# A change to a kernel

A Trainium2 kernel in raw Bass. Each change is traced through the code before it is run; then its result is given, and at the end why.

## The inputs

From the reference program:

~~~python
D_MODEL = 1024
BATCH = 1
SEQ = 512
DEPTH = 1
CHUNK = 64
EPS = 1e-6
N_BRANCH = 2
CONV_DIM = D_MODEL
CONV_WIDTH = 3
SSM_EXPAND = 2
D_SSM = SSM_EXPAND * D_MODEL
SSM_HEAD_DIM = 64
SSM_HEADS = D_SSM // SSM_HEAD_DIM
SSM_GROUPS = 8
SSM_STATE = 128
SSM_CONV_WIDTH = 4
SSM_CONV_DIM = D_SSM + 2 * SSM_GROUPS * SSM_STATE
DT_MIN = 1e-3
DT_MAX = 1e-1
D_FF = 4 * D_MODEL
N_MOD = 6
GRID_W = 64
CTX_LEN = 256
N_MIXERS = 3
D_FF_2 = 4 * D_MODEL
N_DIRS = 2
GLA_HEADS = 4
GLA_DK = D_MODEL // 2
GLA_DV = D_MODEL
GLA_HK = GLA_DK // GLA_HEADS
GLA_HV = GLA_DV // GLA_HEADS
GLA_IN = 2 * GLA_DK + 2 * GLA_DV
GLA_GATE_RANK = 16
GLA_TAU = 16.0
GLA_CHUNK = 64
MLSTM_HEADS = 4
MLSTM_INNER = 2 * D_MODEL
MLSTM_HD = MLSTM_INNER // MLSTM_HEADS
MLSTM_QKV_BLOCK = 4
MLSTM_N_BLOCKS = MLSTM_INNER // MLSTM_QKV_BLOCK
MLSTM_CONV = 4
MLSTM_CHUNK = 64
POOL_WINDOWS = (2, 4, 8, 16)
POOL_GROUP = D_MODEL // len(POOL_WINDOWS)
_drawn_inputs = setup_inputs
def setup_inputs(seed=0):
    out = dict(first_inputs(seed))
    for name, value in second_inputs(seed + 1).items():
        if name != "x":
            out[name + "_2"] = value
    return out
def setup_inputs(seed=0):
    import zlib
    import numpy as np
    out = dict(_drawn_inputs(seed))
    spreads = {}
    factors = {'ssm_conv_b': 8.0,
     'd_skip': 6.867,
     'ssm_norm_w': 3.193,
     'c_ctx_2': 3.812,
     'ada_b_2': 3.274,
     'norm1_g_2': 6.783,
     'norm2_g_2': 19.283,
     'gla_b_a_2': 5.661,
     'gla_g_head_2': 8.0,
     'final_g_2': 7.805}
    for name, (base, spread) in spreads.items():
        noise = np.random.default_rng([zlib.crc32(name.encode()), seed]).standard_normal(out[name].shape)
        drawn = base * np.exp(spread * noise) if base else spread * noise
        out[name] = jnp.asarray(drawn.astype(out[name].dtype))
    for name, factor in factors.items():
        out[name] = (out[name] * factor).astype(out[name].dtype)
    return out
~~~

## The kernel

This version passes the check below. Parts that the changes do not touch are left out, as marked.

~~~python
import concourse.bass as bass
from concourse import mybir
from contextlib import ExitStack
P = 128
D = 1024
T = 512
TC = 256
TA = T + TC
KT = D // P
SSM_GROUPS = 8
HEADS = 32
CH = 128
NCH = T // CH
NGLA = 4
GV = 256
GC = 64
TAU = 16.0
# ... lines 18 to 67 left out
GCON = [("reset_f", TA), ("reset_b", TA), ("mask_f", 128), ("mask_b", 128)]
# ... lines 69 to 73 left out
def build(nc, xT, ctxT, units, w_dt, w_a1, w_a2, ada1, ada2, params, consts, gconsts, outT):
# ... lines 75 to 78 left out
    with ctx:
        base = (nc.sbuf_base + 31) // 32 * 32
        end = nc.sbuf_usable_end // 32 * 32
        class Region:
            def __init__(self, start, size):
                self.at, self.end = start, start + size
            def take(self, name, shape, dt=f32):
                n = 4
                for s in shape[1:]:
                    n *= s
                t = nc.alloc_sbuf_tensor_at(name, shape, dt, offset=self.at)
                self.at += (n + 31) // 32 * 32
                assert self.at <= self.end, (name, self.at, self.end)
# ... lines 92 to 105 stand in the diff
        wraw = rings.take("wraw", [P, RAW, KT * P])
        whi = rings.take("whi", [P, SLOTS, KT * P], f32r)
        wlo = rings.take("wlo", [P, SLOTS, KT * P], f32r)
        RU = rings.end
        ureg = Region(RU, 32768)
        uhi = ureg.take("uhi", [P, KT, T], f32r)
        ulo = ureg.take("ulo", [P, KT, T], f32r)
        RV = ureg.end
        vreg = Region(RV, 65536)
        vhi = vreg.take("vhi", [P, 16, T], f32r)
        vlo = vreg.take("vlo", [P, 16, T], f32r)
        RM = vreg.end
        mreg = Region(RM, 16384)
# ... lines 119 to 121 left out
        x0 = Region(RM, 16384).take("x0", [P, KT, T])
        NT = Region(end - 10240, 10240)
# ... lines 124 to 126 left out
        dtr = Region(RV, 40960)
# ... lines 128 to 132 left out
        sr = Region(RT, WORK)
# ... lines 134 to 147 left out
        v14 = Region(RV + 14 * 2048, 4096)
        slabs = [nc.alloc_sbuf_tensor_at(f"slab{i}", [P, 2 * D], f32, offset=at) for i, at in
                 enumerate([RU + 8192 * i for i in range(4)] + [RV + 40960 + 8192 * i for i in range(3)] + [YS])]
        macc = nc.alloc_sbuf_tensor_at("macc", [P, 2 * D], f32, offset=ES)
        xdt = v14.take("xdt", [P, 2, 256])
        xend = v14.take("xend", [P, 2, 256])
        v14l = Region(RV + 32768 + 14 * 2048, 4096)
# ... lines 155 to 157 left out
        cr = Region(RT, WORK)
# ... lines 159 to 166 left out
        mr = Region(CT, end - CT)
        r1 = mr.take("r1", [P, T])
        hq = mr.take("hq", [P, 2, T])
        gv = Region(RV, 65536)
        kf = gv.take("kf", [P, NGLA, TA])
        qf = gv.take("qf", [P, NGLA, T])
        rf = gv.take("rf", [P, KT, T])
        VT = gv.at
        vt = gv.take("vt", [P, TA // P, D])
        az = gv.take("az", [P, TA])
        wa = Region(VT, 12288)
        wa1 = wa.take("wa1", [P, KT * P])
        wa1h = wa.take("wa1h", [P, KT * P], f32r)
        wa1l = wa.take("wa1l", [P, KT * P], f32r)
        gu = Region(RM, 16384)
        uch = gu.take("uch", [P, KT, TC], f32r)
# ... lines 183 to 190 stand in the diff
        GT = gt.at
        zz = gt.take("zz", [P, TA])
# ... lines 193 to 199 stand in the diff
        psum = [ctx.enter_context(nc.psum_tensor(f"bank{i}", [P, T], f32)) for i in range(8)]
        ident = con[:, CCOL["ident"]:CCOL["ident"] + 128]
        ones = con[:, CCOL["ones"]:CCOL["ones"] + 128]
        last_row = con[:, CCOL["last_row"]:CCOL["last_row"] + 128]
        causal_add = con[:, CCOL["causal_add"]:CCOL["causal_add"] + 128]
# ... lines 205 to 212 left out
        sgs = Region(RV + 8 * 2048, 16384).take("sgs", [P, KT, T])
        w_loaded = [sem(f"w_loaded{i}") for i in range(RAW)]
        w_hi = sem("w_hi")
        w_split = sem("w_split")
        unit_done = sem("unit_done")
        bank_free = [sem(f"bank_free{i}") for i in range(4)]
        in_ld = sem("in_ld"); slab_ld = [sem(f"slab_ld{i}") for i in range(8)]
        x_ld = sem("x_ld")
        def wait(eng, s, v):
            if isinstance(v, int) and v <= 0:
                return
            eng.wait_ge(s, v)
# ... lines 225 to 241 left out
        def hi_part(act, at, quads):
            act.wait_ge(w_loaded[at % RAW], (quads * 2 + at // RAW + 1) * 16)
            wait(act, unit_done, quads * 4 + at - AHEAD)
# ... lines 245 to 258 left out
        def split_products(pe, out, hi, lo, rhs_hi, rhs_lo, first, last, tiles_ready=None):
            for k in range(KT):
# ... lines 261 to 263 left out
                pe.matmul(out, wh, rhs_hi(k), start=first and k == 0, stop=False)
                pe.matmul(out, wh, rhs_lo(k), start=False, stop=False)
                mm = pe.matmul(out, wl, rhs_hi(k), start=False, stop=last and k == KT - 1)
            return mm
        def pe_unit(pe, ph, it, k, rhs_hi, rhs_lo, out_i=None, first=True, last=True, tiles_ready=None):
# ... lines 269 to 272 left out
            if first:
                wait(pe, bank_free[b], it * p["per"][b] + p["used"][b] + p["banks"][:out_i].count(b))
            s = (p["u0"] + k) % SLOTS
            mm = split_products(pe, psum[b][:], whi[:, s, :], wlo[:, s, :], rhs_hi, rhs_lo, first, last, tiles_ready)
            mm.then_inc(unit_done, 1)
        def pe_first_units(pe, ph, norm, units=2, extra=None):
            p = PH[ph]
            outs = [extra] if extra is not None else []
            for u in range(units):
                b, s = p["banks"][u], (p["u0"] + u) % SLOTS
                pe.wait_ge(w_split, p["u0"] + u + 1)
                wait(pe, bank_free[b], p["used"][b])
                outs.append((psum[b], whi[:, s, :], wlo[:, s, :], unit_done))
            for k in range(KT):
                norm.ready(pe, k + 1)
                for out, hi, lo, done in outs:
# ... lines 289 to 291 left out
                    mm = pe.matmul(out[:], wl, u_h(k), start=False, stop=k == KT - 1)
                    if k == KT - 1:
                        mm.then_inc(done, 1)
# ... lines 295 to 298 left out
        norm_sem = {s: sem(f"norm_{s}") for s in ("sq", "added", "summed", "rs", "t", "hi", "u")}
        class Norm:
# ... lines 301 to 310 left out
            def act(self, act, between=lambda: None, first=0, x_ready=lambda act, j: None):
# ... lines 312 to 315 left out
                wait(act, norm_sem["u"], self.all)
# ... lines 317 to 319 left out
            def root(self, act, mean):
# ... lines 321 to 323 left out
                act.activation(self.rs[:, :n], self.rs[:, :n], ACT.Exp, scale=-0.5).then_inc(norm_sem["rs"], 1)
# ... lines 325 to 349 left out
            def dve(self, dve, rs_ready=None, gain=None):
                n = self.n
                dve.wait_ge(norm_sem["rs"], self.one + 1 if rs_ready is None else rs_ready)
                if self.hi is None:
                    for j in range(KT):
                        dve.scalar_tensor_tensor(self.x(j), self.x(j), self.gain(j), self.rs[:, :n],
                                                 ALU.mult, ALU.mult).then_inc(norm_sem["u"], 1)
# ... lines 357 to 373 left out
        def double_square(act, f, j, half=None):
            act.wait_ge(norm_sem["added"], f.adds + j * 2)
            act.activation(nsq[:, 0, :], f.x(j), ACT.Square).then_inc(norm_sem["sq"], 1)
            act.activation(nsq[:, 1, :], f.x(j), ACT.Square, scale=f.gain(j)).then_inc(norm_sem["sq"], 1)
        def double_act(act, f, g):
# ... lines 379 to 382 left out
            act.activation(g.rs[:], g.rs[:], ACT.Exp, scale=-0.5).then_inc(norm_sem["rs"], 1)
            act.activation(f.rs[:], f.rs[:], ACT.Exp, scale=-0.5).then_inc(norm_sem["rs"], 1)
            g.modulate(act)
        def double_pool(pool, f):
            for j in range(KT - 1):
                for i in range(2):
# ... lines 389 to 391 left out
                    else:
                        pool.tensor_tensor(nt[:, i, :], nt[:, i, :], nsq[:, i, :], ALU.add).then_inc(norm_sem["added"], 1)
# ... lines 394 to 409 left out
        S = {n: sem(n) for n in ("cact", "mod_ps", "mod_acc", "dw_ld", "dw_hi", "dw_lo", "dt_ps", "dt_e", "dt_w", "dt_ln", "dt_ac", "dt_ea", "scr_st", "dt_tp", "dt_tok", "dt_last", "dt_lastd", "dt_done", "dt_nega", "pad0", "cv_a", "cv_d", "cv_s", "y_skip", "z_s", "e_ld0", "e_ld1", "e_ld2", "e_ld3", "e_seg", "e_exp", "eac_ld", "pe_a", "dt_dec", "m_rdy", "pe_b", "b_dve", "f_y", "f_sq", "f_pe", "f_ln", "f_rs", "f_n", "f_hi", "f_fin")}
        def pe_a(pe, g, par_, c):
            pe.wait_ge(S["cv_s"], 4 * g + 4)
            if c == 0:
                wait(pe, S["b_dve"], 4 * g)
            b = psum[4 + c % 2]
            wait(pe, S["m_rdy"], 4 * g + c - 1)
# ... lines 417 to 421 left out
        def pe_b(pe, g, par_, c):
            pe.wait_ge(S["m_rdy"], 4 * g + c + 1)
            wait(pe, S["b_dve"], 4 * g + c)
            if c == 0:
                wait(pe, S["f_ln"], g)
            s = slice(c * CH, (c + 1) * CH)
            for h in range(4):
                mm = pe.matmul(psum[6][(h % 2) * 64:(h % 2) * 64 + 64, (h // 2) * CH:(h // 2 + 1) * CH],
                               xdt[:, c % 2, h * 64:(h + 1) * 64], es[:, c, h, :], start=True, stop=True)
            if c > 0:
                for q in range(2):
                    mm = pe.matmul(psum[6][:, 256 + q * CH:256 + (q + 1) * CH], st[:, q * 128:(q + 1) * 128],
                                   bc[:, par_, 1, s], start=True, stop=True)
            if c < NCH - 1:
                mm = pe.matmul(psum[7][:, 0:256], bT[:, c % 2, :], xend[:, c % 2, :], start=True, stop=True)
            mm.then_inc(S["pe_b"], 1)
        def pe_n(pe, g):
            pe.wait_ge(S["f_sq"], g + 1)
            wait(pe, S["b_dve"], 4 * g + 4)
            for q in range(2):
                mm = pe.matmul(psum[6][:], ones, sqs[:, q, :], start=q == 0, stop=q == 1)
            mm.then_inc(S["f_pe"], 1)
# ... lines 444 to 459 left out
        def act_conv(act, g, par_, k, it, ph, ku):
            wait_unit(act, ph, it, ku)
            dst = conv_dst(par_, k)
            if k >= 2:
                wait(act, S["pe_a"], 4 * g)
                wait(act, S["y_skip"], g)
            wait(act, S["cv_d"], 4 * g + k - 1)
# ... lines 467 to 476 left out
        def act_slot(act, k, g, par_, prev, it, ph, ku, here):
            if 1 <= k <= 3 and here:
                act_silu(act, g, par_, k - 1)
            if k == 4 and here:
                act_silu(act, g, par_, 3)
                act.wait_ge(S["e_seg"], 4 * g + NCH - 1)
                act.activation(es[:, :NCH - 1], es[:, :NCH - 1], ACT.Exp).then_inc(S["e_exp"], 1)
            if here and k < 4:
                act_conv(act, g, par_, k, it, ph, ku)
            if here and k >= 4:
                wait_unit(act, ph, it, ku)
                wait(act, S["f_y"], g)
# ... lines 489 to 493 left out
            if k == 5 and here:
                act.wait_ge(S["e_seg"], 4 * g + NCH)
                act.activation(es[:, NCH - 1], es[:, NCH - 1], ACT.Exp).then_inc(S["e_exp"], 1)
            if k == 5 and prev:
# ... lines 498 to 500 left out
                act.activation(srs[:], srs[:], ACT.Exp, scale=-0.5).then_inc(S["f_rs"], 1)
                act.wait_ge(S["f_n"], g)
                act.activation(vhi[:, bass.ds(2 * g - 2, 2), :], ys[:, 1 - par_, :, :], ACT.Copy).then_inc(S["f_hi"], 1)
        def dve_taps(dve, g, par_, k):
            dve.wait_ge(S["cv_a"], 4 * g + k + 1)
            dst = conv_dst(par_, k)
            for tap in range(3):
                last = dve.scalar_tensor_tensor(dst, pads[:, k % 2, tap:tap + T], pcd("ssm_w", 32 * tap + 4 * g + k),
# ... lines 509 to 514 left out
        def dve_a(dve, g, c):
            dve.wait_ge(S["pe_a"], 4 * g + c + 1)
            wait(dve, S["pe_b"], 4 * g + c - 1)
# ... lines 518 to 528 left out
        def dve_b(dve, g, par_, c):
# ... lines 530 to 541 left out
            elif c < NCH - 1:
# ... lines 543 to 545 left out
                dve.tensor_tensor(st[:], st[:], psum[7][:, 0:256], ALU.add)
            dve.drain().then_inc(S["b_dve"], 1)
        def dve_slot(dve, k, g, par_, prev, here):
            if prev:
# ... lines 550 to 557 left out
                if k == 4:
                    dve_b(dve, g - 1, q, 3)
                    dve.wait_ge(S["z_s"], 2 * g)
                    dve.tensor_tensor(ys[:, q, :, :], ys[:, q, :, :], zs[:], ALU.mult).then_inc(S["f_y"], 1)
            if here and k < 4:
                dve_taps(dve, g, par_, k)
            if k == 5:
                if here:
                    dve.wait_ge(S["cv_s"], 4 * g + 4)
                    for q in range(2):
                        last = dve.tensor_scalar(ys[:, par_, q, :], xs[:, q, :], pcd("d_skip", 2 * g + q), None, ALU.mult)
# ... lines 569 to 571 left out
                if prev:
                    q_ = 1 - par_
                    dve.wait_ge(S["f_rs"], g)
                    for q in range(2):
                        dve.scalar_tensor_tensor(ys[:, q_, q, :], ys[:, q_, q, :], pcd("ssm_norm", 2 * g - 2 + q),
                                                 srs[:], ALU.mult, ALU.mult)
# ... lines 578 to 584 left out
        def pool_group(pool, g):
            def load(c):
                wait(pool, S["pe_b"], 4 * g - 4 + c + 1)
# ... lines 588 to 590 left out
            def exponents(c):
                pool.wait_ge(S[f"e_ld{c}"], 16 * g + 16)
                pool.tensor_tensor(es[:, c, :, :], es[:, c, :, :],
                                   causal_add.unsqueeze(1).to_broadcast([P, 4, CH]), ALU.add)
                pool.drain()
                pool.tensor_tensor(es[:, c, :, :], es[:, c, :, :],
                                   acT[:, c, bass.ds(4 * g, 4)].unsqueeze(2).to_broadcast([P, 4, CH]),
# ... lines 598 to 606 left out
            wait(pool, S["b_dve"], 4 * g)
# ... lines 608 to 617 left out
        N2 = {n: sem(n) for n in ("x2_ld", "cc_a", "cc_x", "cc_y", "cc_h", "cc_l", "cg_a", "co_d", "mh", "ml", "wo_d", "ada_ld0", "ada_ld1", "ada_ld2", "ada_ld3", "ada_used", "ada_read", "ada_mod", "r_h", "r_l", "dn_d", "out_st")}
        norm_g = Norm(2, 2, x_tile, T, lambda j: g1s[:, 24 + j:25 + j], lambda j: mod[:, 48 + j:49 + j],
                      u_h, u_l, psum[5], rs=mg[:, 0, :])
        norm_c = Norm(4, 3, lambda j: xc[:, j, :], TC, lambda j: g1s[:, 16 + j:17 + j], lambda j: mod[:, 96 + j:97 + j],
                      lambda j: uch[:, j, :], lambda j: ucl[:, j, :], psum[7])
# ... lines 623 to 629 stand in the diff
            return [psum[b] for b in (((4, 5), (6, 7))[d] if h == 0 else (2, 3))]
        def v_h(k):
            return vhi[:, k, :]
        def v_l(k):
            return vlo[:, k, :]
        def ada_load(pool, laps, src, col0, ks, steps):
            def step(it):
                for n, k in enumerate(ks):
                    wait(pool, N2["ada_used"], it * len(ks) + (laps - 1) * ARING + n + 1)
# ... lines 639 to 641 left out
        def ada_piece(dve, laps, it, ks, n, accs):
            k, per = ks[n], len(ks) // ARING
            dve.wait_ge(N2[f"ada_ld{n % ARING}"], it * (16 * per) + (laps + n // ARING + 1) * 16)
            for ccol, acc0 in accs:
                acc = aacc[:, bass.ds(it * 512 + acc0, 512)]
                w, c = aring[:, n % ARING, :], c_act[:, ccol + k:ccol + k + 1]
                if k == 0:
                    last = dve.tensor_scalar(acc, w, c, None, ALU.mult)
                else:
                    last = dve.scalar_tensor_tensor(acc, w, c, acc, ALU.mult, ALU.add)
            last.then_inc(N2["ada_used"], 1)
            dve.drain()
        def ada_pe(pe, n):
            pe.wait_ge(N2["ada_used"], ADA_PIECES[n - 1])
            wait(pe, N2["ada_mod"], n - 1)
            for j in range(32):
                mm = pe.matmul(psum[7][:, 256 + j:257 + j], aacc[:, j * P:(j + 1) * P], ones[:, 0:1], start=True, stop=True)
            mm.then_inc(N2["ada_read"], 1)
        def ada_dve(dve, n, parts):
            dve.wait_ge(N2["ada_read"], n)
            for dst, src, count, bias in parts:
                dve.tensor_tensor(mod[:, dst:dst + count], psum[7][:, 256 + src:256 + src + count],
                                  par[:, bias:bias + count], ALU.add)
            dve.drain().then_inc(N2["ada_mod"], 1)
        def mlp_up_act(act, ph, done):
            def step(it):
                for k in range(4):
# ... lines 669 to 672 left out
                    wait(act, N2["r_l"], it * 4 + done + k - 1)
# ... lines 674 to 690 left out
        def mlp_down_pe(pe, ph, done, **peel):
            def step(it):
                for k in range(4):
                    half = k % 2
                    pe.wait_ge(N2["r_l"], done + 8 + 8 * half)
                    pe_unit(pe, ph, it, k, lambda t: v_h(t + 8 * half), lambda t: v_l(t + 8 * half), out_i=k // 2,
                            first=half == 0, last=half == 1)
            run(pe, 4, step, **peel)
        def mlp_down_dve(dve, ph, half_b, gate, peel_last=False, beside=lambda it, k: None, **peel):
            def step(it):
                for k in range(4):
# ... lines 702 to 712 left out
                    else:
                        x = xr[:, at, :].rearrange("p a t -> p (a t)")
                        dve.tensor_tensor(m, m, bank(ph, o)[:], ALU.add)
                        dve.drain().then_inc(freed(ph, o), 1)
                        dve.scalar_tensor_tensor(x, m, mod[:, bass.ds(it * 2 + gate + o, 1)], x, ALU.mult, ALU.add)
                        dve.drain().then_inc(N2["dn_d"], 1)
            run(dve, 4, step, peel_last, **peel)
        def out_hi(act, ph, square, before=lambda: None):
# ... lines 721 to 733 left out
            for j in (6, 7):
                square(j, j % 2)
        def only_hi(act, ph, peel_last=False):
            p = PH[ph]
            def step(it):
# ... lines 739 to 748 stand in the diff
            if h > 0:
                pe.wait_ge(G["ktc"], n)
            b4, b5 = prep_banks(h, d)
            w, a = wa2c[32 * d:32 * d + 16, :], az[32 * d:32 * d + 16, :]
            pe.matmul(b4[:], w, a[:, TC:], start=True, stop=True)
            pe.matmul(b5[:, :TC], w, a[:, :TC], start=True, stop=True).then_inc(G["z_d"], 1)
        def gate_act(act, h, d):
# ... lines 756 to 758 left out
            act.wait_ge(G["z_d"], n + 1)
            wait(act, G["ktp"], n)
            for func, dst in ((ACT.Abs, ez), (ACT.Identity, zz)):
# ... lines 762 to 764 left out
            act.activation(ez[:], ez[:], ACT.Exp, scale=-1.0)
            act.drain()
            act.activation(ez[:], ez[:], ACT.Ln, bias=1.0).then_inc(G["za"], 1)
        def logs_dve(dve, h, d):
            dve.wait_ge(G["za"], 2 * h + d + 1)
            dve.scalar_tensor_tensor(ez[:], zz[:], 0.0, ez[:], ALU.min, ALU.subtract)
            dve.drain()
            way = 1 if d == 0 else -1
            dve.tensor_tensor_scan(zz[:, ::way], reset[d][:, ::way], ez[:, ::way], 0.0, ALU.mult, ALU.add)
# ... lines 774 to 793 stand in the diff
            pool.tensor_tensor(q, q, qf[:, h, :], ALU.mult)
            pool.tensor_tensor(k, k, kf[:, h, TC:], ALU.mult)
            pool.drain().then_inc(G["zl"], 1)
        def keys_pe(pe, h, d):
            pe.wait_ge(G["kd"], 2 * h + d + 1)
            for i in range(TA // P):
                b = prep_banks(h, d)[i // 4]
                mm = pe.transpose(b[:, (i % 4) * P:(i % 4 + 1) * P], ez[:, i * P:(i + 1) * P], ident)
            mm.then_inc(G["ktp"], 1)
        def keys_act(act, h, d):
            b4, b5 = prep_banks(h, d)
            act.wait_ge(G["ktp"], 2 * h + d + 1)
            act.activation(kdT[h % 2][:, d, 0:4, :], b4[:].rearrange("p (i k) -> p i k", i=4), ACT.Copy)
            act.activation(kdT[h % 2][:, d, 4:6, :], b5[:, :TC].rearrange("p (i k) -> p i k", i=2), ACT.Copy)
            act.drain().then_inc(G["ktc"], 1)
        def head_values(h, i, v0=0, v1=GV):
            return vt[:, i, h * GV + v0:h * GV + v1]
# ... lines 811 to 820 stand in the diff
            wait(pe, G["o_ln"], h)
            scores(1)
            wait(pe, G["o_n"], h)
            for p in range(4):
                if 1 <= p < 3:
                    scores(p + 1)
                pe.wait_ge(G["att_d"], h * 4 + p + 1)
                s = slice(p * P, (p + 1) * P)
                for v in range(2):
                    mm = pe.matmul(psum[6 + v][:, s], head_values(h, 2 + p, v * P, v * P + P), atts[:, p % 2, :],
                                   start=p == 0, stop=False, skip_group_check=True)
                mm.then_inc(G["o_p"], 1)
        def att_dve(dve, h, p):
            dve.wait_ge(G["att_p"], h * 4 + p + 1)
            wait(dve, G["o_p"], h * 4 + p - 1)
# ... lines 836 to 874 stand in the diff
            act.wait_ge(G["o_sum"], h + 1)
            act.activation(nrs[:], psum[0][:], ACT.Ln, scale=1.0 / GV, bias=eps)
            act.drain().then_inc(G["o_ln"], 1)
            act.activation(nrs[:], nrs[:], ACT.Exp, scale=-0.5).then_inc(G["o_rs"], 1)
        def out_hi_act(act, h):
            act.wait_ge(G["o_n"], h + 1)
            act.activation(uhi[:, 2 * h:2 * h + 2, :], nt[:], ACT.Copy).then_inc(G["o_hi"], 1)
        def out_pe(pe, h):
            pe.wait_ge(G["o_sq"], h + 1)
            pe.wait_ge(G["att_d"], h * 4 + 4)
            for v in range(2):
                mm = pe.matmul(psum[0][:], ones, nsq[:, v, :], start=v == 0, stop=v == 1)
            mm.then_inc(G["o_sum"], 1)
        def out_gated_dve(dve, h):
            dve.wait_ge(G["o_rs"], h + 1)
            for v in range(2):
                dve.scalar_tensor_tensor(nt[:, v, :], psum[6 + v][:], pc("g_head", h * 2 + v), nrs[:], ALU.mult, ALU.mult)
            dve.drain()
            dve.tensor_tensor(nt[:], nt[:], rf[:, 2 * h:2 * h + 2, :], ALU.mult)
            dve.drain().then_inc(G["o_n"], 1)
        def out_lo_dve(dve, h):
            at = slice(2 * h, 2 * h + 2)
            dve.wait_ge(G["o_hi"], h + 1)
            dve.tensor_tensor(ulo[:, at, :], nt[:], uhi[:, at, :].bitcast(f32), ALU.subtract)
# ... lines 899 to 916 stand in the diff
            more = h + 1 < NGLA
            if h > 0:
                out_act(act, h - 1)
            if more:
                gate_act(act, h + 1, 0)
            if h > 0:
                out_hi_act(act, h - 1)
            if more:
                decay_act(act, h + 1, 0)
                keys_act(act, h + 1, 0)
                gate_act(act, h + 1, 1)
                decay_act(act, h + 1, 1)
                keys_act(act, h + 1, 1)
# ... lines 930 to 954 stand in the diff
            pe.wait_ge(w_split, p["u0"] + k + 1)
            pe.wait_ge(bank_free[b], p["used"][b] + p["banks"][:k].count(b))
            split_products(pe, psum[b][:], whi[:, s, :], wlo[:, s, :], u_h, u_l, True, True)
            split_products(pe, psum[4 + k % 2][:, :TC], whi[:, s, :], wlo[:, s, :], lambda t: uch[:, t, :],
# ... lines 959 to 983 left out
        def _(pool):
# ... lines 985 to 998 left out
            double_pool(pool, norm_f1)
            pool.wait_ge(N2["ada_read"], 3)
            pool.dma_start(xc[:], ctxT.rearrange("(k p) t -> p k t", p=P)).then_inc(G["xc_ld"], 16)
            pool.dma_start(gcon[:], gconsts).then_inc(G["gcon_ld"], 16)
# ... lines 1003 to 1009 stand in the diff
                for d in range(2):
                    pool.dma_start(wa2c[32 * d:32 * d + 16, :], w_a2[d, :, bass.ds(h * P, P)]).then_inc(G["wa2_ld"], 16)
            gates(0)
            for h in range(NGLA):
                decayed_pool(pool, h, 0)
                if h + 1 < NGLA:
# ... lines 1016 to 1020 left out
        def _(act):
            act.wait_ge(in_ld, 32)
            act.activation(c_act[:], par[:, PCOL["c"]:PCOL["c"] + 24], ACT.Silu).then_inc(S["cact"], 1)
            def before_modulation():
                act.wait_ge(S["dw_ld"], 16)
                act.activation(dwh[:], dw[:], ACT.Copy).then_inc(S["dw_hi"], 1)
                act.activation(nega[:], pc("a_log"), ACT.Exp).then_inc(S["dt_nega"], 1)
# ... lines 1028 to 1037 left out
            act.activation(de[:], de[:], ACT.Exp, scale=-1.0).then_inc(S["dt_e"], 1)
# ... lines 1039 to 1042 left out
            act.activation(dea[:], dac[:], ACT.Exp).then_inc(S["dt_ea"], 1)
# ... lines 1044 to 1051 left out
            act.activation(decT[:], psum[4][:, 0:128].rearrange("p (c h) -> p c h", c=NCH), ACT.Exp
                           ).then_inc(S["dt_dec"], 1)
            act.wait_ge(S["dt_lastd"], 1)
            act.activation(endT[:], endT[:], ACT.Exp)
# ... lines 1056 to 1077 left out
            def conv(it):
                for k in range(4):
                    split_hi(act, "conv", it, k)
                    wait_unit(act, "conv", it, k)
                    if k == 0:
                        wait(act, N2["cc_x"], it)
# ... lines 1084 to 1118 left out
            act.wait_ge(G["wa1_ld"], 16)
            act.activation(wa1h[:], wa1[:], ACT.Copy).then_inc(G["wa1_h"], 1)
            norm_g.ready(act, 8)
            act.wait_ge(G["xc_ld"], 16)
# ... lines 1123 to 1129 left out
            act.wait_ge(G["az_d"], 1)
            act.activation(az[:, TC:], psum[4][:], ACT.Copy)
            act.activation(az[:, :TC], psum[5][:, :TC], ACT.Copy)
            act.drain().then_inc(G["az_a"], 1)
            for k in range(4):
# ... lines 1135 to 1137 left out
                act.activation(kf[:, k, :TC], psum[4 + k % 2][:, :TC], ACT.Copy).then_inc(G["g_k"], 1)
                act.drain().then_inc(freed("gla_k", k), 1)
            for k in range(8):
                split_hi(act, "gla_v", 0, k)
                wait_unit(act, "gla_v", 0, k)
                wait(act, G["v_t"], k - 1)
                act.activation(vf[:, k % 2, TC:], bank("gla_v", k)[:], ACT.Copy)
                act.activation(vf[:, k % 2, :TC], psum[4 + k % 2][:, :TC], ACT.Copy).then_inc(G["v_a"], 1)
                act.drain().then_inc(freed("gla_v", k), 1)
            act.wait_ge(G["v_t"], 8)
# ... lines 1148 to 1175 left out
        def _(dve):
            dve.wait_ge(in_ld, 32)
            dve.wait_ge(S["cact"], 1)
            for k in range(KT):
# ... lines 1180 to 1182 left out
                else:
                    last = dve.scalar_tensor_tensor(macc[:], slabs[k][:], c_act[:, k:k + 1], macc[:], ALU.mult, ALU.add)
# ... lines 1185 to 1200 left out
            dve.tensor_scalar(dd[:], de[:], 1.0, None, ALU.add).then_inc(S["dt_w"], 1)
# ... lines 1202 to 1217 left out
            dve.tensor_tensor_scan(dac[:], resets, dr[:], 0.0, ALU.mult, ALU.add).then_inc(S["dt_ac"], 1)
# ... lines 1219 to 1222 left out
            dve.tensor_tensor(endT[:], endT[:], dtT[:], ALU.mult).then_inc(S["dt_done"], 1)
# ... lines 1224 to 1251 left out
            def conv(it):
                for k in range(4):
# ... lines 1254 to 1256 left out
                    if k == 1:
                        dve.wait_ge(N2["cc_a"], it + 1)
                        wait_unit(dve, "conv", it, 1)
                        dve.tensor_tensor(ccx[:, 2:], ccs[:], bank("conv", 1)[:], ALU.mult).then_inc(N2["cc_x"], 1)
# ... lines 1261 to 1267 left out
                    if k == 2:
                        wait_unit(dve, "conv", it, 2)
                        wait(dve, N2["cc_h"], it)
                        dve.tensor_tensor(cy[:], ct[:], bank("conv", 2)[:], ALU.mult).then_inc(N2["cc_y"], 1)
# ... lines 1272 to 1283 left out
            def conv_out(it):
                for k in range(4):
# ... lines 1286 to 1291 left out
                    dve.tensor_tensor(m, m, ct[:], ALU.add).then_inc(N2["co_d"], 1)
# ... lines 1293 to 1305 left out
            def w_o(it):
                for k in range(4):
# ... lines 1308 to 1311 left out
                    dve.scalar_tensor_tensor(x, bank("w_o", k)[:], mod[:, bass.ds(it * 4 + 16 + k, 1)], x,
                                             ALU.mult, ALU.add).then_inc(N2["wo_d"], 1)
# ... lines 1314 to 1339 left out
            dve.wait_ge(G["wa1_h"], 1)
            dve.tensor_tensor(wa1l[:], wa1[:], wa1h[:].bitcast(f32), ALU.subtract).then_inc(G["wa1_l"], 1)
# ... lines 1342 to 1352 left out
            for k in range(9):
                if k < 8:
                    split_lo(dve, "gla_v", 0, k)
                if k >= 1:
                    j = k - 1
                    dve.wait_ge(G["v_t"], j + 1)
                    dve.tensor_copy(vt[:, 0:4, j * P:(j + 1) * P], psum[6][:].rearrange("p (i v) -> p i v", i=4))
                    dve.tensor_copy(vt[:, 4:6, j * P:(j + 1) * P], psum[7][:, :TC].rearrange("p (i v) -> p i v", i=2))
                    dve.drain().then_inc(G["v_d"], 1)
            dve.wait_ge(G["gcon_ld"], 16)
            dve.wait_ge(G["am0"], 1)
# ... lines 1364 to 1377 left out
            def gla_o(it):
                for k in range(4):
# ... lines 1380 to 1382 left out
                    dve.scalar_tensor_tensor(x, bank("gla_o", k)[:], mod[:, bass.ds(it * 4 + 64 + k, 1)], x,
                                             ALU.mult, ALU.add).then_inc(G["go_d"], 1)
# ... lines 1385 to 1393 left out
        def _(pe):
# ... lines 1395 to 1397 left out
            for j in range(16):
                mm = pe.matmul(psum[7][:, 256 + j:257 + j], macc[:, j * P:(j + 1) * P], ones[:, 0:1], start=True, stop=True)
            mm.then_inc(S["mod_ps"], 1)
            pe.wait_ge(S["dw_lo"], 1)
            pe_first_units(pe, "ssm0", norm_a, 1, (psum[4], dwh, dwl, S["dt_ps"]))
            def ssm(it, ph, k0, g, par_, prev):
                for k in range(6):
                    if prev or k > 0:
                        pe_unit(pe, ph, it, k0 + k, u_h, u_l)
                    if not prev and k == 1:
                        pe.wait_ge(S["dt_ac"], 1)
                        for a, src in ((0, dd), (1, dac)):
                            for c in range(NCH):
                                mm = pe.transpose(psum[5][:, a * 128 + c * 32:a * 128 + c * 32 + 32],
                                                  src[0:HEADS, c * CH:(c + 1) * CH], ident[0:HEADS, 0:HEADS])
                        mm.then_inc(S["dt_tp"], 1)
# ... lines 1414 to 1437 left out
            def plain(ph, hi, lo, norm=None):
                p = PH[ph]
                def step(it):
                    first = norm is not None and isinstance(it, int)
# ... lines 1442 to 1462 left out
            pe.wait_ge(G["wa1_l"], 1)
            split_products(pe, psum[4][:], wa1h[:], wa1l[:], u_h, u_l, True, True)
            split_products(pe, psum[5][:, :TC], wa1h[:], wa1l[:], lambda t: uch[:, t, :], lambda t: ucl[:, t, :],
                           True, True, lambda t: norm_c.ready(pe, t + 1)).then_inc(G["az_d"], 1)
            for k in range(4):
                if k == 0:
                    pe.wait_ge(G["az_a"], 1)
                wait(pe, G["g_k"], k - 1)
                both(pe, "gla_k", k)
            for k in range(9):
                if k < 8:
                    if k < 2:
                        pe.wait_ge(G["g_k"], 3 + k)
                    wait(pe, G["v_a"], k - 1)
                    both(pe, "gla_v", k)
                if k >= 1:
                    j = k - 1
                    pe.wait_ge(G["v_a"], j + 1)
                    wait(pe, G["v_d"], j)
                    for i in range(TA // P):
                        b = psum[6] if i < 4 else psum[7]
                        mm = pe.transpose(b[:, (i % 4) * P:(i % 4 + 1) * P], vf[:, j % 2, i * P:(i + 1) * P], ident)
                    mm.then_inc(G["v_t"], 1)
            pe.wait_ge(G["v_d"], 8)
# ... lines 1487 to 1500 left out
            pe.wait_ge(G["o_lo"], NGLA)
# ... lines 1502 to 1533 left out
    for at, n in ((0, 4), (512, 4), (1024, 8), (2048, 8)):
# ... lines 1535 to 1573 left out
    at = np.arange(TA) % GC
# ... lines 1575 to 1608 left out
~~~

## The check

Each version is built for the chip and then run in the instruction-level simulator with its race detector on. The run must end, and the outputs must be finite and agree with the reference within bounds. A version can fail by a data race, a semaphore race, a deadlock, NaN or inf, wrong values, a read of memory that it has not written, or a refusal by the build. The simulator fills memory that was never written with NaN and refuses most reads of bytes that still belong to an earlier tile.

## Change 1, to the kernel above

~~~diff
--- before.py
+++ after.py
@@ -92,14 +92,14 @@
                 return t
         def sem(name):
             return ctx.enter_context(nc.semaphore(name))
-        keep = Region(base, 7488)
+        keep = Region(base, 7648)
         par = keep.take("par", [P, NPAR])
         con = keep.take("con", [P, NCON])
         mod = keep.take("mod", [P, 112 + 16])
         g1s = keep.take("g1s", [P, 40])
         c_act = keep.take("c_act", [P, 24])
-        glb = keep.take("glb", [P, 2, 12])
-        gld = keep.take("gld", [P, 2, 2, 12])
+        glb = keep.take("glb", [P, 2, 18])
+        gld = keep.take("gld", [P, 2, 2, 18])
         tick = keep.take("tick", [P, 1])
         RW = keep.end
         rings = Region(RW, 40960)
@@ -183,8 +183,12 @@
         ucl = gu.take("ucl", [P, KT, TC], f32r)
         gm = Region(RM, 16384)
         kdT = [gm.take(f"kdT{i}", [P, 2, TA // P, P]) for i in range(2)]
+        kdf = [nc.alloc_sbuf_tensor_at(f"kdf{h}", [P, 2, TA // P - 2, GC], f32,
+                                       offset=RM + 6144 if h == 0 else RV + NGLA * TA * 4 + (h - 1) * T * 4)
+               for h in range(NGLA)]
         gst = gm.take("gst", [P, 2, GV])
         atts = gm.take("atts", [P, 2, P])
+        am = gm.take("am", [P, 2, P])
         gt = Region(RT + 16384, end - 10240 - RT - 16384)
         gcon = gt.take("gcon", [P, NGCON])
         wa2c = gt.take("wa2c", [P, P])
@@ -193,7 +197,6 @@
         ez = gt.take("ez", [P, TA])
         qd = [gt.take("qd0", [P, 2, T]), nc.alloc_sbuf_tensor_at("qd1", [P, 2, T], f32, offset=RU + 6 * 2048)]
         ki = [gt.take("ki0", [P, 2, T]), nc.alloc_sbuf_tensor_at("ki1", [P, 2, T], f32, offset=RU + 14 * 2048)]
-        am = gt.take("am", [P, 2, P])
         gx = Region(GT, 8192)
         xc = gx.take("xc", [P, KT, TC])
         vf = Region(GT, 6144).take("vf", [P, 2, TA])
@@ -623,7 +626,7 @@
         norm_m = Norm(5, 4, x_tile, T, lambda j: g1s[:, 32 + j:33 + j], lambda j: mod[:, 72 + j:73 + j],
                       u_h, u_l, psum[6])
         norm_f2 = Norm(6, 5, x_tile, T, lambda j: pc("final_2", j), None, None, None, psum[6])
-        G = {n: sem(n) for n in ("xc_ld", "gcon_ld", "wa1_ld", "wa1_h", "wa1_l", "az_d", "az_a", "g_k", "v_a", "v_t", "v_d", "wa2_ld", "z_d", "exq", "za", "zl", "zb", "ex", "kd", "ktp", "ktc", "att_p", "att_d", "o_p", "st_p", "st_d", "o_sq", "o_sum", "o_ln", "o_rs", "o_n", "o_hi", "o_lo", "am0", "go_d")}
+        G = {n: sem(n) for n in ("xc_ld", "gcon_ld", "wa1_ld", "wa1_h", "wa1_l", "az_d", "az_a", "g_k", "v_a", "v_t", "v_d", "wa2_ld", "z_d", "exq", "qs", "za", "zl", "zb", "ex", "kd", "ktp", "ktc", "att_p", "att_d", "o_p", "st_p", "st_d", "o_sq", "o_sum", "o_ln", "o_rs", "o_n", "o_hi", "o_lo", "am0", "go_d")}
         mask = [gcon[:, GCOL[f"mask_{x}"]:GCOL[f"mask_{x}"] + P].bitcast(i32) for x in "fb"]
         reset = [gcon[:, GCOL[f"reset_{x}"]:GCOL[f"reset_{x}"] + TA] for x in "fb"]
         def prep_banks(h, d):
@@ -739,10 +742,10 @@
                 for k in range(p["n"]):
                     split_hi(act, ph, it, k)
             run(act, p["steps"], step, peel_last)
-        def chunk_of(d, i):
+        def pair_of(d, i):
             if d == 0:
                 return i
-            return 3 - i if i < 4 else 15 - i
+            return 1 - i if i < 2 else 7 - i
         def gate_pe(pe, h, d):
             n = 2 * h + d
             pe.wait_ge(G["wa2_ld"], h * 32 + 32)
@@ -774,20 +777,32 @@
             dve.drain()
             z3 = zz[:].rearrange("p (c t) -> p c t", t=GC)
             edge = GC - 1 if d == 0 else 0
-            dve.tensor_copy(glb[:, d, :], z3[:, :, edge])
+            dve.tensor_copy(glb[:, d, 0:12], z3[:, :, edge])
             dve.tensor_tensor(ez[:].rearrange("p (c t) -> p c t", t=GC), z3,
                               z3[:, :, edge:edge + 1].to_broadcast([P, 12, GC]), ALU.subtract)
+            dve.drain()
+            pairs = glb[:, d, 0:12].rearrange("p (r a) -> p r a", a=2)
+            dve.tensor_tensor(glb[:, d, 12:18], pairs[:, :, 0], pairs[:, :, 1], ALU.add)
             dve.drain().then_inc(G["zb"], 1)
         def decay_act(act, h, d):
             act.wait_ge(G["zb"], 2 * h + d + 1)
-            act.activation(ez[:], ez[:], ACT.Exp, scale=-1.0 / TAU).then_inc(G["ex"], 1)
             act.activation(gld[:, h % 2, d, :], glb[:, d, :], ACT.Exp, scale=1.0 / TAU)
+            act.activation(ez[:], ez[:], ACT.Exp, scale=-1.0 / TAU)
+            act.drain().then_inc(G["ex"], 1)
             act.activation(qd[h % 2][:, d, :], zz[:, TC:], ACT.Exp, scale=1.0 / TAU)
             act.activation(ki[h % 2][:, d, :], zz[:, TC:], ACT.Exp, scale=-1.0 / TAU)
             act.drain().then_inc(G["exq"], 1)
+        def chunk_decays(h, d, a):
+            g = gld[:, h % 2, d, 0:12].rearrange("p (r a) -> p r a", a=2)
+            return g[:, :, a:a + 1].to_broadcast([P, TA // P, GC])
         def keys_dve(dve, h, d):
             dve.wait_ge(G["ex"], 2 * h + d + 1)
-            dve.tensor_tensor(ez[:], ez[:], kf[:, h, :], ALU.mult).then_inc(G["kd"], 1)
+            dve.tensor_tensor(ez[:], ez[:], kf[:, h, :], ALU.mult)
+            dve.drain()
+            first = ez[:].rearrange("p (r a t) -> p r a t", a=2, t=GC)[:, :, d, :]
+            dve.tensor_copy(kdf[h][:, d, :, :], first[:, 2:, :])
+            dve.drain()
+            dve.tensor_tensor(first, first, chunk_decays(h, d, 1 - d), ALU.mult).then_inc(G["kd"], 1)
         def decayed_pool(pool, h, d):
             pool.wait_ge(G["exq"], 2 * h + d + 1)
             q, k = qd[h % 2][:, d, :], ki[h % 2][:, d, :]
@@ -811,10 +826,14 @@
         def att_pe(pe, h):
             def scores(p):
                 s = slice(p * P, (p + 1) * P)
+                b = psum[1 - p % 2]
                 wait(pe, G["att_d"], h * 4 + p - 1)
                 for d in range(2):
-                    mm = pe.matmul(psum[1 - p % 2][:, d * P:(d + 1) * P], ki[h % 2][:, d, s], qd[h % 2][:, d, s],
-                                   start=True, stop=True)
+                    pe.matmul(b[:, d * P:(d + 1) * P], ki[h % 2][:, d, s], qd[h % 2][:, d, s], start=True, stop=True)
+                for d in range(2):
+                    at = p * P + (1 - d) * GC
+                    mm = pe.matmul(b[d * GC:(d + 1) * GC, 2 * P + d * GC:2 * P + (d + 1) * GC], kdf[h][:, d, p, :],
+                                   qd[h % 2][:, d, at:at + GC], start=True, stop=True)
                 mm.then_inc(G["att_p"], 1)
             pe.wait_ge(G["zl"], h * 2 + 2)
             scores(0)
@@ -836,39 +855,47 @@
             dve.tensor_copy(tick[:], con[:, 0:1])
             for d in range(2):
                 dve.copy_predicated(am[:, d, :], mask[d], psum[1 - p % 2][:, d * P:(d + 1) * P])
+            for d in range(2):
+                dve.tensor_copy(am[d * GC:(d + 1) * GC, d, (1 - d) * GC:(2 - d) * GC],
+                                psum[1 - p % 2][d * GC:(d + 1) * GC, 2 * P + d * GC:2 * P + (d + 1) * GC])
             dve.drain()
             dve.tensor_tensor(atts[:, p % 2, :], am[:, 0, :], am[:, 1, :], ALU.add).then_inc(G["att_d"], 1)
             dve.drain()
+        def queries_dve(dve, h):
+            dve.wait_ge(G["att_p"], h * 4 + 4)
+            for d in range(2):
+                q = qd[h % 2][:, d, :].rearrange("p (r a t) -> p r a t", a=2, t=GC)[:, :, 1 - d, :]
+                dve.tensor_tensor(q, q, chunk_decays(h, d, d)[:, 2:, :], ALU.mult)
+            dve.drain().then_inc(G["qs"], 1)
         def states_pe(pe, h, first, last):
             for s in range(first, last):
                 i, d = s // 2, s % 2
-                c = chunk_of(d, i)
-                wait(pe, G["st_d"], h * 22 + s - 1)
+                r = pair_of(d, i)
+                wait(pe, G["st_d"], h * 10 + s - 1)
                 if i == 0:
                     pe.wait_ge(G["ktc"], h * 2 + 2)
-                if i >= 4:
-                    t = slice((c - 4) * GC, (c - 3) * GC)
+                if i >= 2:
+                    t = slice((r - 2) * P, (r - 1) * P)
+                    pe.wait_ge(G["qs"], h + 1)
                     for v in range(2):
                         mm = pe.matmul(psum[6 + v][:, t], gst[:, d, v * P:(v + 1) * P], qd[h % 2][:, d, t], start=False,
-                                       stop=s == 23, skip_group_check=True)
-                if i < 11:
-                    r = slice((c % 2) * GC, (c % 2 + 1) * GC)
-                    mm = pe.matmul(psum[4 + d][:, 0:GV], kdT[h % 2][r, d, c // 2, :], head_values(h, c // 2)[r, :],
-                                   start=True, stop=True)
+                                       stop=s == 11, skip_group_check=True)
+                if i < 5:
+                    mm = pe.matmul(psum[4 + d][:, 0:GV], kdT[h % 2][:, d, r, :], head_values(h, r), start=True, stop=True)
                 mm.then_inc(G["st_p"], 1)
         def states_dve(dve, h, first, last):
             for s in range(first, last):
                 i, d = s // 2, s % 2
-                c = chunk_of(d, i)
-                dve.wait_ge(G["st_p"], h * 24 + s + 1)
+                r = pair_of(d, i)
+                dve.wait_ge(G["st_p"], h * 12 + s + 1)
                 if i == 0:
                     dve.tensor_copy(gst[:, d, :], psum[4 + d][:, 0:GV]).then_inc(G["st_d"], 1)
                 else:
-                    dve.scalar_tensor_tensor(gst[:, d, :], gst[:, d, :], gld[:, h % 2, d, c:c + 1], psum[4 + d][:, 0:GV],
-                                             ALU.mult, ALU.add).then_inc(G["st_d"], 1)
+                    dve.scalar_tensor_tensor(gst[:, d, :], gst[:, d, :], gld[:, h % 2, d, 12 + r:13 + r],
+                                             psum[4 + d][:, 0:GV], ALU.mult, ALU.add).then_inc(G["st_d"], 1)
                 dve.drain()
         def out_act(act, h):
-            act.wait_ge(G["st_p"], h * 24 + 24)
+            act.wait_ge(G["st_p"], h * 12 + 12)
             for v in range(2):
                 act.activation(nsq[:, v, :], psum[6 + v][:], ACT.Square)
             act.drain().then_inc(G["o_sq"], 1)
@@ -899,18 +926,18 @@
             dve.drain().then_inc(G["o_lo"], 1)
         def head_pe(pe, h):
             more = h + 1 < NGLA
-            states_pe(pe, h, 0, 4)
+            states_pe(pe, h, 0, 2)
             if h > 0:
                 out_pe(pe, h - 1)
             if more:
                 gate_pe(pe, h + 1, 0)
-            states_pe(pe, h, 4, 8)
+            states_pe(pe, h, 2, 4)
             att_pe(pe, h)
-            states_pe(pe, h, 8, 14)
+            states_pe(pe, h, 4, 5)
             if more:
                 keys_pe(pe, h + 1, 0)
                 gate_pe(pe, h + 1, 1)
-            states_pe(pe, h, 14, 24)
+            states_pe(pe, h, 5, 12)
             if more:
                 keys_pe(pe, h + 1, 1)
         def head_act(act, h):
@@ -930,25 +957,26 @@
         def head_dve(dve, h):
             more = h + 1 < NGLA
             states_dve(dve, h, 0, 4)
-            states_dve(dve, h, 4, 8)
             att_dve(dve, h, 0)
             if h > 0:
                 out_gated_dve(dve, h - 1)
+            if more:
+                logs_dve(dve, h + 1, 0)
             att_dve(dve, h, 1)
             att_dve(dve, h, 2)
-            if more:
-                logs_dve(dve, h + 1, 0)
             att_dve(dve, h, 3)
+            queries_dve(dve, h)
             if h > 0:
                 out_lo_dve(dve, h - 1)
             if more:
                 keys_dve(dve, h + 1, 0)
-            states_dve(dve, h, 8, 16)
+            states_dve(dve, h, 4, 7)
             if more:
                 logs_dve(dve, h + 1, 1)
-            states_dve(dve, h, 16, 22)
+            states_dve(dve, h, 7, 9)
             if more:
                 keys_dve(dve, h + 1, 1)
+            states_dve(dve, h, 9, 10)
         def both(pe, ph, k):
             p = PH[ph]
             b, s = p["banks"][k], (p["u0"] + k) % SLOTS
@@ -1003,7 +1031,7 @@
             pool.wait_ge(N2["dn_d"], 8)
             pool.dma_start(wa1[:], w_a1).then_inc(G["wa1_ld"], 16)
             norm_c.pool(pool)
-            pool.wait_ge(G["az_a"], 1)
+            pool.wait_ge(G["v_t"], 8)
             pool.memset(am[:], 0.0).then_inc(G["am0"], 1)
             def gates(h):
                 wait(pool, G["z_d"], h * 2)
~~~

### Trace

1. Inventory, in diff order.
 - `keep` grows from 7488 to 7648 bytes; `glb` and `gld` go from 12 to 18 columns.
 - New `kdf[0..3]` overlay RM+6144 and slots of `qf`; `am` moves from `gt` into `gm`.
 - New semaphore `qs`; `chunk_of` becomes `pair_of`.
 - `logs_dve` adds six pair sums; `decay_act` is reordered; `keys_dve` saves `kdf` and scales the first chunk.
 - `scores` adds two 64x64 products in columns 256:384; `att_dve` copies them into `am`; `queries_dve` scales `qd` in place.
 - The state loop shrinks to 12 PE steps and 10 DVE steps, and the head schedules move.
 - The `am` memset now waits for `v_t` 8.

2. Space. `glb` was 96 bytes and is now 144, padded to 160. `gld` was 192 and is now 288. The growth is 64+96 = 160, and 7488+160 = 7648, which is 239·32, so alignment holds. `gm` holds 2·6144 + 2048 (`gst`) + 1024 (`atts`) + 1024 (`am`) = 16384, exactly its size. `gt` loses 160 bytes at its start but no longer holds the 1024 of `am`. The slack of the WORK regions is in left-out lines.

3. Do the `kdf` overlays hit live data? Each is 2·4·64·4 = 2048 bytes. `kf` is 4·768·4 = 12288, so `kdf[h]` for h≥1 lies exactly on `qf[:, h-1, :]`. That slot is read last by `decayed_pool(h-1, 1)`, which increments `zl`. PE waits `zl` at 2(h-1)+2 before the scores of head h-1, and DVE has passed `att_p` of those scores before `keys_dve(h, 0)`. The chain pool, PE, DVE orders the overwrite.

4. `kdf[0]` is at RM+6144..8192, inside `uch` earlier and in `kdT[1]` later. The `uch` reads end with the `gla_v` units; DVE waits `v_t` 8 in its k=8 trip, and PE issues the eighth transpose group after unit 7. The Trainium skill says matmuls complete in program order. For the later use, `keys_act(1,0)` waits `ktp`, incremented by `keys_pe(1,0)`, which PE reaches after `att_pe(0)`. Both ends are ordered.

5. `am` at RM+15360 lies on the tail of `ucl`. `pool.wait_ge(G["v_t"], 8)` follows the last `ucl` read, and DVE waits `am0`. Could the longer pool wait block itself? The printed PE path to `v_t` 8 needs `v_a` and `v_d`, not the later pool loads of `wa2c`. Other users of RM's last 1024 bytes are not printed.

6. Who writes `gld` before `keys_dve` reads it? `decay_act` writes `gld`, then `ez`, and only `act.drain()` increments `ex`; `keys_dve` waits `ex`. The pair sums in `glb[:, d, 12:18]` follow a drain after the copy, and `zb` sits on a drain. Slot reuse of `gld` by head h+1 comes after `zb` from `logs_dve(h+1, ·)`, behind all states of head h-1 on DVE.

7. Is the algebra right? For d=0 the first chunk is a=0, for d=1 it is a=1. `[:, :, d, :]` selects it, and it is scaled by `chunk_decays(h, d, 1 - d)`, the later chunk's decay. `kdf` is copied before that scaling, with drains on both sides. Queries of the later chunk (`1 - d`) get the first chunk's decay (`d`), for pairs 2 to 5. State decay uses column 12+r. For d=1, `pair_of` yields 1,0,5,4,3,2, the reverse order by pairs. The algebra agrees with the old recurrence.

8. Cross scores: d=0 writes partitions 0:64, columns 256:320, with queries at p·128+64; d=1 writes partitions 64:128, columns 320:384, with queries at p·128. `am` receives rows 0:64, columns 64:128, and rows 64:128, columns 0:64. These are key-by-query positions. Source and destination start partitions agree, and K=128 with M=64 starts at column tile 0 or 64. Each product has start and stop, so clearing bits loses no partial sum. PE reuse of the bank waits `att_d` at 4h+p-1, the read two trips earlier.

9. In-place `qd`: `queries_dve` waits `att_p` 4h+4, the end of all scores; PE waits `qs` h+1 before any state product. Pool's products are behind `zl`. Rewriting the slot by `decay_act(h+2, 0)` comes after `out_act(h)`, which waits `st_p` 12h+12.

10. State counts. PE s=2 waits `st_d` 10h+1, s=6 waits 10h+5, s=10 waits 10h+9, s=11 waits 10h+10. DVE increments for s=0..9, so every wait names the update of step s-2 and can be met. At h=1, s=0 waits 9, covering step 8, the last reader of bank 4. `st_p` gives 12 per head.

11. Deadlock run for head h. DVE states 0..3 need PE s=3, which waits for `out_pe(h-1)`; its `o_sq` needs only `st_p` 12h. PE then waits `o_n` h, served by `out_gated_dve(h-1)` after `att_dve(h,0)`. `logs_dve(h+1,0)` needs `za`, and ACT's gate needs `z_d`, issued by PE before attention. After `qs`, PE does s=4, then `keys_pe(h+1,0)` on `kd`, served before DVE's states 4..6. PE s=11 needs DVE step 9, after `keys_dve(h+1,1)`, whose `ex` comes from ACT without that PE step. No cycle appears.

12. One same-engine question remains: in `att_dve` the block copies write `am` bytes inside the access pattern of the preceding `copy_predicated`, with no drain between. The Trainium skill calls the VectorE queue strict FIFO and warns about read-after-write; this is write after write, and the later copy reads only PSUM. The mask should leave those blocks untouched, as the zero memset implies, though its values are in left-out lines. The drain before the addition covers its reads. How the detector treats this overlap is not established, so a small risk stays.

13. Does PE see `kdf[h]` for both directions? `keys_pe(h,1)` waits `kd` 2h+2, on the product after the drained copies; for head 0, `ktc` 2 carries it.

14. Weighing: no certain fault was found. The riskiest new access is `kdf` over live `qf` or `uch`, closed by `pe.wait_ge(G["zl"], h * 2 + 2)` with `att_p`, and by `v_t` 8. The remaining doubts are the undrained overlap in `am` and unseen users of RM's tail. The forecast is a pass.

Verdict before the run: it passes the check (chance of passing: 80 in 100).

### Result

The version failed with a data race.

~~~text
RaceCondition: Single-core race (core 0)
WRITE(am_134) without proper synchronization with prior op WRITE(am_134) which is DVE instruction #1065, but this WRITE is only synchronized with DVE instructions through #1063.
Prior Instruction I-5099 : DVE CopyPredicated out=[dt.float32@am_134_set:[[256, 128], [1, 128]]] in=[dt.int32@gcon_135_set+1536:[[1792, 128], [1, 128]], dt.float32@bank1_set:[[512, 128], [1, 128]]] 
Current Instruction I-5101 : DVE TensorCopy out=[dt.float32@am_134_set+64:[[256, 64], [1, 64]]] in=[dt.float32@bank1_set+256:[[512, 64], [1, 64]]] 
~~~

## Trying a fix

Step 12 named this overlap and left it open. Current instruction I-5101 copies `bank1` columns 256:320 into `am` at +64, inside the area of DVE #1065, the `CopyPredicated` I-5099, while synchronized only through #1063. A drain must separate the two loops in `att_dve`.

~~~diff
--- before.py
+++ after.py
@@ -856,4 +856,5 @@
             for d in range(2):
                 dve.copy_predicated(am[:, d, :], mask[d], psum[1 - p % 2][:, d * P:(d + 1) * P])
+            dve.drain()
             for d in range(2):
                 dve.tensor_copy(am[d * GC:(d + 1) * GC, d, (1 - d) * GC:(2 - d) * GC],
~~~

The drain completes both predicated writes before either block copy, and the two copies touch disjoint parts of `am`. The existing drain still covers the addition. No semaphore count or space total changes. `keys_dve` already drains between its overlapping accesses, and the products in `queries_dve` are disjoint by direction. What remains is a later fault hidden by this stop, in the overlays on `uch` or `qf` or in left-out lines; a pass is more likely. Chance of passing: 84 in 100.

The patched version passed the check.

The run confirms that one `dve.drain()` between the two loops in `att_dve` is enough for the check; a chip run was not made. The patch makes the order that the message found missing, and nothing else differs. No part of the change is undone, and the printed code shows no second place to mend.

## Why change 1 failed

The deciding rule comes from the message: for two overlapping VectorE writes the checker asks for a completed ordering, and queue order does not count. Before the change, the two predicated writes took separate halves, `d` = 0 and 1, and the drains around the addition separated them from the reader and the next call.

Harm on a chip is unclear and not run. The mask probably also leaves those blocks unwritten, though its values are in left-out lines. The drain may therefore change no value on a chip; the runs show only that the check asks for this order.

The trace in hindsight. Step 12 reached the right lines and released them. It saw the overlap "with no drain between", then set strict FIFO and "write after write" against the warning. It left open how the detector treats such a pair and called the risk small, and step 14 named `kdf` as the riskiest access. The message counts the whole output pattern and asks for completion.

The printed code pointed the other way. In `logs_dve` and `keys_dve` a `dve.drain()` stands between an operation and the next dependent one, and this change adds such drains itself, while the predicated loop and the copy loop touch with none.

The deciding figures of steps 2 to 5 and 10 hold: 160 bytes of growth, `am` at RM+15360, and `st_d` waits that can all be met. The patched version passed with the `kdf` overlays in place.

To carry over. When a change adds a second write into part of a buffer that an earlier instruction on the same VectorE queue just wrote, look for a drain or semaphore between the two, counting the full output pattern even of a predicated copy; this checker did not accept queue order for that pair.
